# A change to a kernel

A Trainium2 kernel in raw Bass. Each change is traced through the code before it is run; then its result is given, and at the end why.

## The inputs

From the reference program:

~~~python
D_MODEL = 1024
BATCH = 1
SEQ = 2048
DEPTH = 1
D_MIX = D_MODEL
DN_WIDTH = D_MIX // 2
DN_HEADS = 4
DN_HEAD_DIM = DN_WIDTH // DN_HEADS
DN_CONV = 4
DN_CHUNK = 64
CF_WIDTH = D_MIX - DN_WIDTH
CF_KERNEL = 31
IN_COLS = 4 * DN_WIDTH + 2 * DN_HEADS + 2 * CF_WIDTH
N_GROUPS = 8
EXPERTS_PER_GROUP = 8
N_EXPERTS = N_GROUPS * EXPERTS_PER_GROUP
TOP_K = 2
D_EXPERT = D_MODEL // 2
MOE_BLOCK = 128
EPS = 1e-6
N_MOD = 6
kernel_name = "hybrid_deltanet_conformer_hmoe_block"
F32 = jnp.float32
_drawn_inputs = setup_inputs
def setup_inputs(seed: int = 0) -> dict:
    key = jax.random.key(seed)
    ks = jax.random.split(key, 32)
    L, D = DEPTH, D_MODEL
    nrm = lambda k, shape, s: jax.random.normal(k, shape, F32) * s
    gain = lambda k, shape: 1.0 + 0.02 * jax.random.normal(k, shape, F32)
    dt = jnp.exp(jax.random.uniform(ks[7], (L, DN_HEADS), F32) * (math.log(0.1) - math.log(1e-3)) + math.log(1e-3))
    return {
        "x": nrm(ks[0], (BATCH, SEQ, D), 1.0),
        "c": nrm(ks[1], (BATCH, D), 1.0),
        "w_ada": nrm(ks[2], (L, D, N_MOD * D), 0.5 * D ** -0.5),
        "b_ada": nrm(ks[3], (L, N_MOD * D), 0.02),
        "norm_pre_mix": gain(ks[4], (L, D)),
        "norm_post_mix": gain(ks[5], (L, D)),
        "w_in": nrm(ks[6], (L, D, IN_COLS), D ** -0.5),
        "dn_conv_w": nrm(ks[8], (L, DN_CONV, 3 * DN_WIDTH), DN_CONV ** -0.5),
        "dn_a_log": jnp.log(jax.random.uniform(ks[9], (L, DN_HEADS), F32, 1.0, 16.0)),
        "dn_dt_bias": dt + jnp.log(-jnp.expm1(-dt)),
        "dn_norm_w": gain(ks[10], (L, DN_HEAD_DIM)),
        "cf_pw1_b": nrm(ks[11], (L, 2 * CF_WIDTH), 0.02),
        "cf_dw_w": nrm(ks[12], (L, CF_KERNEL, CF_WIDTH), CF_KERNEL ** -0.5),
        "cf_dw_b": nrm(ks[13], (L, CF_WIDTH), 0.02),
        "cf_ln_w": gain(ks[14], (L, CF_WIDTH)),
        "cf_ln_b": nrm(ks[15], (L, CF_WIDTH), 0.02),
        "w_out": nrm(ks[16], (L, D_MIX, D), D_MIX ** -0.5),
        "norm_pre_ffn": gain(ks[17], (L, D)),
        "norm_post_ffn": gain(ks[18], (L, D)),
        "w_router_group": nrm(ks[19], (L, D, N_GROUPS), D ** -0.5),
        "b_router_group": nrm(ks[20], (L, N_GROUPS), 0.01),
        "w_router_expert": nrm(ks[21], (L, D, N_EXPERTS), D ** -0.5),
        "b_router_expert": nrm(ks[22], (L, N_EXPERTS), 0.01),
        "w_gate": nrm(ks[23], (L, N_EXPERTS, D, D_EXPERT), D ** -0.5),
        "w_up": nrm(ks[24], (L, N_EXPERTS, D, D_EXPERT), D ** -0.5),
        "w_down": nrm(ks[25], (L, N_EXPERTS, D_EXPERT, D), D_EXPERT ** -0.5),
    }
def setup_inputs(seed=0):
    import zlib
    import numpy as np
    out = dict(_drawn_inputs(seed))
    spreads = {}
    factors = {'cf_ln_b': 2.693, 'norm_post_ffn': 8.0, 'b_router_expert': 2.887}
    for name, (base, spread) in spreads.items():
        noise = np.random.default_rng([zlib.crc32(name.encode()), seed]).standard_normal(out[name].shape)
        drawn = base * np.exp(spread * noise) if base else spread * noise
        out[name] = __import__('jax').numpy.asarray(drawn.astype(out[name].dtype))
    for name, factor in factors.items():
        out[name] = (out[name] * factor).astype(out[name].dtype)
    return out
~~~

## The kernel

This version passes the check below. Parts that the changes do not touch are left out, as marked.

~~~python
import itertools
from contextlib import ExitStack
import numpy as np
import concourse.bass as bass
from concourse import mybir
from concourse.alu_op_type import AluOpType as ALU
P = 128
SEQ, D = 2048, 1024
NCH = SEQ // P
KD = D // P
HEADS, HD = 4, 128
DNW = HEADS * HD
CFW = D - DNW
CFG = CFW // P
DNT, CFT = 4, 31
QKVG = 3 * DNW // P
# ... lines 17 to 20 left out
NG, EPG = 8, 8
NE = NG * EPG
NR = NG + NE
DE = 512
KE = DE // P
EPS = 1e-6
ROOT_D = float(D) ** 0.5
# ... lines 28 to 38 left out
I_STEP = I_SHORT + SHORT
I_COLS = I_STEP + STEPS + 1
INV = LEVELS - 1
FREED = INV - 1
EARLY = NCH - 2
ADA = 6 * D // 512
ADA_FIRST = 4
PT = 32
# ... lines 47 to 53 stand in the diff
FORCED = float(1 << 18)
FIRST_RANK, LAST_RANK = GROUPS, NE - 1
F32, BF16, I32, U32 = mybir.dt.float32, mybir.dt.bfloat16, mybir.dt.int32, mybir.dt.uint32
ACT = mybir.ActivationFunctionType
AXX = mybir.AxisListType.X
CH_C, CH_NPRE, CH_NFFN = 0, KD, 2 * KD
CH_DNW = 3 * KD
CH_CFB = CH_DNW + QKVG * DNT
CH_CFW = CH_CFB + 2 * CFG
CH_DWB = CH_CFW + CFG * CFT
CH_LNW, CH_LNB = CH_DWB + CFG, CH_DWB + 2 * CFG
# ... lines 65 to 70 left out
R_COLS = R_RB + NR
# ... lines 72 to 89 left out
def over_cols(ap, n):
    return ap.unsqueeze(2).to_broadcast([ap.shape[0], ap.shape[1], n])
def over_heads(ap, n):
    return ap.unsqueeze(1).to_broadcast([ap.shape[0], n, ap.shape[1]])
def build_mixer(nc, t, r, dram):
    sems = []
    with ExitStack() as own:
        def sb(name, shape, dt=F32):
            return own.enter_context(nc.sbuf_tensor(name, shape, dt))
# ... lines 99 to 106 left out
        cv, qkvT, mixT = t.late[:, 0:QKVG, :], t.late[:, QKVG:2 * QKVG, :], t.late[:, 2 * QKVG:, :]
        cvf = sb("cvf", [P, CFG, P])
        glut_zn = sb("glut_zn", [P, CFG + HEADS, P])
        glut, zn, zg = glut_zn[:, 0:CFG, :], glut_zn[:, CFG:, :], sb("zg", [P, HEADS, HD])
        small = sb("small", [P, 104])
        h2n = sb("h2n", [P, D])
        sq = cv[:, 0:HEADS, :]
        x1 = sb("x1", [P, D])
# ... lines 115 to 123 left out
        M, S = sb("M", [P, HEADS, P]), sb("S", [P, HEADS, P])
# ... lines 125 to 129 left out
        ssk, eps_k, ssk1, rk, bk, bh, sqk = (ksum[:, 4 * n:4 * n + 4] for n in range(7))
        lnsq = sq[:, 0:CFG, :]
        lnd = cv[:, 2 * HEADS, :]
        csum2, csum = cv[:, HEADS:HEADS + 2, :], cv[:, HEADS + 2, :]
        (ss0, rs0, ss1, rs1, ss2, rs2, v0, v1, v2) = (small[:, n:n + 1] for n in range(9))
        ssn = small[:, 10:14]
        bal, en, e8 = small[:, 26:34], small[:, 34:42], small[:, 42:50]
        l4, sp4, g4 = small[:, 50:54], small[:, 54:58], small[:, 58:62]
# ... lines 138 to 143 stand in the diff
        lnv, lnr = sb("ln_variance", [P, 1]), sb("ln_rstd", [P, 1])
        lgs = sb("lgs", [P, NR])
        adab = sb("ada_bias", [P, 4 * KD])
        cact, selc = sb("c_act", [P, KD]), sb("tile_rows", [P, 1])
        wa = [t.wout[:, 4 * u:4 * u + 4, :].rearrange("p a (b c) -> p (a b) c", c=512) for u in range(2)]
        wa += [t.win[:, :, 2 * DNW:3 * DNW], t.win[:, :, COL_Z:COL_Z + DNW]]
        pb = [h2n[:, 512 * u:512 * u + 512] for u in range(2)]
        bias, barow = x1[:, 0:512], x1[0:2 * KD, 512:512 + P]
        def ps(name, shape):
            return own.enter_context(nc.psum_tensor(name, shape, F32))
        wide = ps("wide_ps", [P, D])
        pj = [ps("pj0_ps", [P, 4, P]), ps("pj1_ps", [P, 4, P])]
# ... lines 156 to 159 left out
        pjf = [bank[:].rearrange("p a b -> p (a b)") for bank in pj]
        wideT = wide[:].rearrange("p (k c) -> p k c", k=KD)
        ada_part, ada_sum = wide[:, 0:512], wide[:, 512:1024]
        e_cn, e_col, e_rows, e_ids = pjf[1][:, 0:NE], pjf[1][0:NE, NE:NE + 1], pjf[1][:, P:P + 2 * NE], pjf[1][0:1, 2 * P:2 * P + 2]
        m_ssq, m_gate = misc[:, 0:8], misc[:, 8:16]
        m_mean, m_lnr, m_lg, m_var = misc[:, 128:256], misc[:, 256:384], misc[:, 384:384 + NR], misc[:, 40:41]
# ... lines 166 to 194 left out
        (xr_loaded, mix_ps, mix_ss, mix_var, mix_rstd, mix_normed, x1_ready, x1_ss, x1_var, x1_rstd,
         h2n_ready, x1_out, h2n_out, h2T_ps, h2T_ready, lg_ps, lg_ready, lg_out, o_den, consts_set) = map(sem, (
            "xr_loaded", "mix_ps", "mix_ss", "mix_var", "mix_rstd", "mix_normed", "x1_ready", "x1_ss",
            "x1_var", "x1_rstd", "h2n_ready", "x1_out", "h2n_out", "h2T_ps", "h2T_ready", "lg_ps",
            "lg_ready", "lg_out", "o_den", "consts_set"))
        inverse_step = sem("inverse_step")
        choice_step, early_in = sem("choice_step"), sem("early_logits_in")
        params_in, rows_in, late_in, bias_in, vector_once, tensor_once, scalar_once = map(sem, (
# ... lines 203 to 210 stand in the diff
        wout_in = [sem("w_out_in0"), sem("w_out_in1")]
        ada_ps, part_read, sum_ps, sum_read, g2_out = map(sem, (
            "ada_ps", "ada_part_read", "ada_sum_ps", "ada_sum_read", "g2_out"))
        ident = t.cst[:, C_ID, :]
        identb = t.cst[:, C_LV + LEVELS - 1, 0:BK]
        strict = t.cst[:, C_LV + LEVELS - 1, BK:P]
        def kept_of(l):
            return over_heads(t.cst[:, C_LV + l, 0:BK], HEADS)
        xd = dram["x"].rearrange("(n p) d -> n p d", p=P)
        x1d = dram["x1"].rearrange("(n p) d -> n p d", p=P)
        h2d = dram["h2"].rearrange("(n p) d -> n p d", p=P)
# ... lines 222 to 228 left out
            return n if n < ADA_FIRST else n % 2
        block = own.enter_context(nc.Block())
        @block.sync
        def _(sp):
            def load_x(j):
                sp.wait_ge(xnT_ps, j)
                sp.dma_start(xin[:], chunk(xd, j)).then_inc(x_loaded, 16)
            def load_xr(i):
# ... lines 237 to 242 stand in the diff
                sp.dma_start(chunk(x1d, i), x1[:]).then_inc(x1_out, 16)
                sp.wait_ge(h2n_ready, i + 1)
                sp.dma_start(chunk(h2d, i), h2n[:]).then_inc(h2n_out, 16)
                if isinstance(i, int) and i >= EARLY:
                    return
                sp.wait_ge(lg_ready, i + 1)
                sp.dma_start(chunk(dram["lg"], i), lgs[:]).then_inc(lg_out, 16)
            def load_ada(n):
# ... lines 251 to 267 left out
            for n in range(ADA_FIRST, ADA):
                load_ada(n)
            for u in range(2):
                sp.wait_ge(ada_ps, ADA - 1 + u)
                sp.dma_start(t.wout[:, 4 * u:4 * u + 4, :], dram["w_out"][:, 4 * u:4 * u + 4, :]).then_inc(wout_in[u], 16)
            sp.wait_ge(sum_read, ADA)
            sp.dma_start(dram["g2"], h2n[0:1, :]).then_inc(g2_out, 16)
# ... lines 275 to 281 left out
            sp.dma_start(t.c.lg[:, 0:EARLY, :], dram["lg"][0:EARLY].rearrange("t p e -> p t e")).then_inc(early_in, 16)
# ... lines 283 to 292 left out
            sp.wait_ge(*ONCE["first_ready"])
# ... lines 294 to 302 left out
        def _(pe):
            def ada(n):
                u, biased = slot_of(n), n // 2 in (2, 5)
                pe.wait_ge(wa_in[u], 16 if n < ADA_FIRST else 16 * (n // 2))
                pe.wait_ge(*ONCE["c_silu"])
                pe.wait_ge(part_read, n)
                for k in range(KD):
                    col = k % (P // PT) * PT
                    mm = pe.matmul(ada_part[col:col + PT, :], cact[:, k:k + 1].to_broadcast([P, PT]), wa[u][:, k, :],
                                   start=(k < P // PT), stop=(k >= P // PT and not (biased and col == 0)))
                if biased:
                    pe.wait_ge(bias_in, 16)
                    mm = pe.matmul(ada_part[0:PT, :], ident[:, n:n + 1].to_broadcast([P, PT]), bias, start=False, stop=True)
                mm.then_inc(ada_ps, 1)
            def ada_total(n):
                pe.wait_ge(part_read, n + 1)
                pe.wait_ge(sum_read, n)
                pe.wait_ge(*ONCE["selc_set"])
                pe.wait_ge(*ONCE["adab_set"])
                m, u = n // 2, n % 2
                if m < 2:
                    for k in range(4):
                        mm = pe.matmul(ada_sum[:, k:k + 1], pb[u][:, k * P:(k + 1) * P], selc[:], start=True, stop=True)
                elif m in (3, 4):
                    for k in range(KD):
                        mm = pe.matmul(ada_sum[rows(u), k:k + 1], pb[u].rearrange("p (q k) -> p k q", k=KD)[:, k, :],
                                       selc[:], start=True, stop=True)
                else:
                    mm = pe.matmul(ada_sum, selc[:].to_broadcast([P, P]), pb[u], start=True, stop=True)
                mm.then_inc(sum_ps, 1)
            def front_transposes(j):
# ... lines 334 to 336 left out
                for k in range(KD):
                    mm = pe.transpose(pj[1 - k // 4][:, k % 4, :], xin[:, k * P:(k + 1) * P], ident)
                mm.then_inc(xnT_ps, 1)
            def project(j, first, last):
                for g in range(first, last):
                    col, bank, written, reader, same = ITEMS[g // 4]
                    if isinstance(j, int) and j == 0 and g % 4 == 0:
# ... lines 344 to 348 left out
                    for k in range(KD):
                        mm = pe.matmul(pj[bank][:, g % 4, :], t.win[:, k, col + (g % 4) * P:col + (g % 4 + 1) * P],
# ... lines 351 to 353 left out
            def project_z(j, part):
                if isinstance(j, int) and j == 0:
# ... lines 356 to 517 left out
            def project_cf(i, begin, end):
                pe.wait_ge(cf_ready, i + 1)
                pe.wait_ge(mix_normed, i)
                for half, k in [(half, k) for half in range(2) for k in range(HEADS, KD)][begin:end]:
                    pe.matmul(wide[:, half * 512:(half + 1) * 512], mixT[:, k, :],
                              t.wout[:, k, half * 512:(half + 1) * 512], start=(k == HEADS), stop=False)
            def project_out(i, first, last):
                if first:
                    pe.wait_ge(cf_ready, i + 1)
                    pe.wait_ge(h2T_ready, i)
                else:
                    pe.wait_ge(oT_ready, i + 1)
# ... lines 530 to 535 stand in the diff
                                       t.wout[:, k, half * 512:(half + 1) * 512], start=(k == HEADS), stop=(k == HEADS - 1))
# ... lines 537 to 544 stand in the diff
            def router(i, lns, rows_T=mixT):
                pe.wait_ge(h2T_ready, i + 1)
                pe.wait_ge(cfn_ready, lns)
                for k in range(KD):
                    if isinstance(i, int) and i == NCH - 1 and k == KD // 2:
                        pe.wait_ge(*ONCE["h2T_late"])
# ... lines 551 to 562 stand in the diff
                    if n < ADA:
                        ada(n)
            BESIDE = (2, 2, 1, 1, 1, 1)
            def turn(i, before, front, ahead):
                j = i + 1
                if not (isinstance(i, int) and i == 0):
                    keys(i)
                ada_turn(i, 7)
# ... lines 571 to 588 left out
                for l, groups in enumerate(BESIDE):
# ... lines 590 to 593 left out
                    if l < 3:
                        ada_turn(i, 10 + l)
                    if l == 1:
                        ln_var(i)
                    if l == 2:
                        ln_spread(i)
                    if front:
                        project(j, done, done + groups)
# ... lines 602 to 607 stand in the diff
                last_n(i)
                if front:
                    project(j, 19, 20)
                new_values(i)
                if front:
                    project_z(j, 0)
                state_and_output(i)
                if front:
# ... lines 616 to 623 left out
            def filled(n, wide_cols=False):
                for _ in range(n):
                    if wide_cols:
                        pe.matmul(pjf[0], ident, t.cst[:, C_UI:C_UI + 4, :], start=True, stop=True)
                    else:
                        pe.matmul(pj[0][:, 0, :], ident, t.cst[:, C_UI, :], start=True, stop=True)
            def early_counts():
                pe.wait_ge(*ONCE["early_tot"])
# ... lines 632 to 634 left out
            def first_rows():
                pe.wait_ge(*ONCE["picked"])
                for n in range(2):
                    pe.matmul(e_rows[:, n * NE:(n + 1) * NE], first_at[0:NE, n:n + 1].to_broadcast([NE, P]),
# ... lines 639 to 641 left out
            def last_turn(i):
# ... lines 643 to 646 left out
                filled(10)
                keys_on_state(i)
                first_transposes(i)
                filled(3)
                eliminate(i, 0)
                ln_mean(i)
                filled(3)
                eliminate(i, 1)
                filled(3)
                eliminate(i, 2)
                filled(3)
                eliminate(i, 3)
                ln_var(i)
                filled(3)
                eliminate(i, 4)
                filled(2)
# ... lines 663 to 665 left out
                last_p(i)
                last_n(i)
                new_values(i)
                output_alone(i)
                project_cf(i, 0, 6)
                head_transposes(i)
                project_cf(i, 6, 8)
                project_out(i, 0, HEADS)
# ... lines 674 to 682 stand in the diff
            pe.wait_ge(rows_in, 96)
            pe.matmul(ada_sum[:, 0:2 * KD], barow, ident[0:2 * KD, 0:2 * KD], start=True, stop=True).then_inc(tensor_once, 1)
            ada(0)
            front_transposes(0)
            ada(1)
            ada_total(0)
            ada(2)
            ada_total(1)
# ... lines 691 to 713 left out
        def _(act):
# ... lines 715 to 718 left out
            def front_hT(j, first=0, last=KD):
                act.wait_ge(xnT_ps, j + 1)
                act.wait_ge(z_ps, j)
                for k in range(first, last):
                    ins = act.activation(hT[:, k, :], pj[1 - k // 4][:, k % 4, :], ACT.Identity, bias=t.B1[:, k:k + 1],
                                         scale=t.A1[:, k:k + 1])
                if last == KD:
                    ins.then_inc(hT_ready, 1)
            def front_glu_a(j):
                act.wait_ge(cfa_ps, j + 1)
                act.wait_ge(halo_cf, j + 1)
                for g in range(CFG):
                    ins = act.activation(cfpre[:, g, CFT - 1:], pj[1][:, g, :], ACT.Identity, bias=t.halfb[:, g:g + 1], scale=0.5)
                ins.then_inc(cfa_evac, 1)
            def front_glu_b(j):
                act.wait_ge(cfb_ps, j + 1)
                act.wait_ge(glu_done, j)
                for g in range(CFG):
                    ins = act.activation(glut[:, g, :], pj[0][:, g, :], ACT.Tanh,
                                         bias=t.halfb[:, CFG + g:CFG + g + 1], scale=0.5)
                ins.then_inc(cfb_evac, 1)
            def front_qkv(j, n, written, evac):
# ... lines 741 to 743 left out
                bank = pj[1 - n % 2]
# ... lines 745 to 753 left out
            def front_gates(j):
# ... lines 755 to 758 left out
                act.activation(l4, e8[:, 4:8], ACT.Ln, bias=1.0).then_inc(ba_ln, 1)
# ... lines 760 to 787 left out
            def ln_act(i, first=0, last=CFG, routed=None):
                act.wait_ge(cfn_ready, i + 1)
                act.wait_ge(lg_ps, i if routed is None else routed)
                for g in range(first, last):
                    ins = act.activation(mixT[:, HEADS + g, :], xc[:, g, :], ACT.Silu,
                                         bias=t.chp[:, CH_LNB + g:CH_LNB + g + 1],
                                         scale=t.chp[:, CH_LNW + g:CH_LNW + g + 1])
# ... lines 795 to 813 left out
            def last_p_evac(i):
                act.wait_ge(p6_ps, i + 1)
                act.wait_ge(n6_ps, i)
                act.activation(P6[rows(1), :, :], b5[rows(1), 0:2, :].rearrange("p a (b c) -> p (a b) c", b=2),
                               ACT.Copy, scale=-1.0).then_inc(p6_ready, 1)
# ... lines 819 to 824 left out
            def heads(i):
                act.wait_ge(oT_ps, i + 1)
                act.copy(mixT[:, 0:HEADS, :], b7[:]).then_inc(oT_ready, 1)
            def mix_squares(i):
                act.wait_ge(mix_ps, i + 1)
                act.activation(junk[:], wide[:], ACT.Square, accum_out=ss1).then_inc(mix_ss, 1)
            def x1_squares(i):
                act.wait_ge(x1_ready, i + 1)
                act.activation(junk[:], x1[:], ACT.Square, accum_out=ss2).then_inc(x1_ss, 1)
# ... lines 834 to 856 stand in the diff
                key_squares(i)
                mix_squares(i - 1)
                first_evac(i)
                level_evac(i, 0)
                level_evac(i, 1)
                ln_square(i)
                level_evac(i, 2)
                x1_squares(i - 1)
# ... lines 865 to 883 left out
            def ada_turn(i, n):
                if isinstance(i, int) and i == 0:
                    ada_evac(n)
            def turn(i, before, front, ahead):
# ... lines 888 to 902 left out
                if before:
                    h2(i - 1)
# ... lines 905 to 935 left out
            def row(a, n):
                return dram["rows"][:, a:a + n].to_broadcast([P, n])
# ... lines 938 to 943 left out
            act.dma_start(t.rbias[:], row(R_RB, NR)).then_inc(rows_in, 16)
            act.wait_ge(*ONCE["bias_cleared"])
            act.dma_start(bias[0:ADA, :], dram["rows"][0, R_ADA:R_ADA + 6 * D].rearrange("(n c) -> n c", n=ADA)).then_inc(bias_in, 16)
# ... lines 947 to 954 left out
            act.wait_ge(sum_read, 3)
            front_hT(0, 0, KD // 2)
            ada_evac(3)
            act.wait_ge(sum_read, ADA_FIRST)
            front_hT(0, KD // 2, KD)
            act.dma_start(t.G1[:], row(R_NPM, D)).then_inc(late_in, 16)
            act.dma_start(t.wr[:], dram["w_r"]).then_inc(late_in, 16)
            act.wait_ge(*ONCE["params_set"])
# ... lines 963 to 967 left out
            front_qkv(0, 2, v_ps, v_evac)
            qkv(0)
            front_z(0)
            ada_evac(4)
            front_gates(0)
            front_hT(1)
            ada_evac(5)
# ... lines 975 to 980 stand in the diff
            last_turn(NCH - 1)
        @block.gpsimd
        def _(pool):
            def rsqrt_row(src, mid, dst, after, var, done, j):
                pool.wait_ge(after, j + 1)
                pool.tensor_tensor(mid, src, eps_d, ALU.add).then_inc(var, 1)
                pool.wait_ge(var, j + 1)
                pool.tensor_tensor(dst, mid, hp[:, 0:1], ALU.pow).then_inc(done, 1)
            def front_rstd(j):
                pool.wait_ge(xn_ready, j)
                rsqrt_row(ss0, v0, rs0, x_ss, x_var, x_rstd, j)
# ... lines 992 to 1048 left out
            def ln_rstd(i):
# ... lines 1050 to 1053 left out
                pool.tensor_tensor(lnd, ident, lnr[:].to_broadcast([P, P]), ALU.mult).then_inc(lnd_ready, 1)
# ... lines 1055 to 1074 left out
            pool.wait_ge(*ONCE["masks_set"])
            def turn(i, before, front, ahead):
                j = i + 1
                key_norms(i)
                if before:
                    rsqrt_row(ss1, v1, rs1, mix_ss, mix_var, mix_rstd, i - 1)
                key_scales(i)
                if before:
                    rsqrt_row(ss2, v2, rs2, x1_ss, x1_var, x1_rstd, i - 1)
# ... lines 1084 to 1096 left out
            def last_turn(i):
                key_norms(i)
                key_scales(i)
                rsqrt_row(ss1, v1, rs1, mix_ss, mix_var, mix_rstd, i - 1)
                first_gv(i)
                channel_sum(i)
                square_sum(i)
                rsqrt_row(ss2, v2, rs2, x1_ss, x1_var, x1_rstd, i - 1)
# ... lines 1105 to 1111 stand in the diff
            front_gU(0)
            front_z(0)
            front_EU(0)
            turn(0, False, True, True)
            with pool.Fori(1, NCH - 2) as i:
                turn(i, True, True, True)
            turn(NCH - 2, True, True, False)
            last_turn(NCH - 1)
        @block.vector
        def _(dve):
            def front_xn(j):
                dve.wait_ge(x_rstd, j + 1)
                dve.wait_ge(x_ss, j + 1)
                dve.tensor_scalar(xin[:], xin[:], rs0, ROOT_D, ALU.mult, ALU.mult).then_inc(xn_ready, 1)
# ... lines 1126 to 1238 left out
            def level_v(i, l):
                dve.wait_ge(el_ps, i * INV + l)
                dve.tensor_tensor(V[:].rearrange("p (b s) c -> p b s c", b=2),
                                  b56[:, :, 4 * BK:6 * BK].rearrange("p b (s c) -> p b s c", s=2),
                                  t.cst[:, C_LV + l, 0:BK].unsqueeze(1).unsqueeze(1).to_broadcast([P, 2, 2, BK]),
# ... lines 1244 to 1253 left out
                dve.wait_ge(x_ready, i + 1)
                dve.tensor_tensor(o2[:], o1[:], o1[:], ALU.mult).then_inc(o2_ready, 1)
                dve.wait_ge(o2_ready, i + 1)
                dve.tensor_reduce(oss, o2[:], AXX, ALU.add).then_inc(o_ss, 1)
            def gate(i):
                dve.wait_ge(o_rs, i + 1)
                dve.tensor_tensor(o1[:], o1[:], over_cols(orr, P), ALU.mult).then_inc(o_scaled, 1)
                dve.wait_ge(z_ready, i + 1)
# ... lines 1262 to 1289 stand in the diff
                ins.then_inc(choice_step, 1)
                dve.wait_ge(choice_step, choices[0])
            o2_ready, o_scaled = sem("o2_ready"), sem("o_scaled")
            def ada_read(n):
                dve.wait_ge(sum_ps, n + 1)
                m, u = n // 2, n % 2
                half, r = slice(4 * u, 4 * u + 4), rows(u)
                if m == 0:
                    ins = dve.tensor_tensor(t.B1[:, half], ada_sum[:, 0:4], adab[:, half], ALU.add)
                elif m == 1:
                    dve.tensor_tensor(t.A1[:, half], ada_sum[:, 0:4], adab[:, KD + 4 * u:KD + 4 * u + 4], ALU.add).then_inc(vector_once, 1)
                    dve.wait_ge(*ONCE[f"scale1_{u}"])
                    ins = dve.scalar_tensor_tensor(t.A1[:, half], t.A1[:, half], 1.0,
                                                   t.chp[:, CH_NPRE + 4 * u:CH_NPRE + 4 * u + 4], ALU.add, ALU.mult)
                elif m == 2:
                    dve.wait_ge(late_in, 32)
                    part = t.G1[:, 512 * u:512 * u + 512]
                    ins = dve.scalar_tensor_tensor(part, part, ROOT_D, ada_sum, ALU.mult, ALU.mult)
                elif m == 3:
                    ins = dve.tensor_tensor(t.B2[r, :], ada_sum[r, 0:KD], adab[r, 2 * KD:3 * KD], ALU.add)
                elif m == 4:
                    dve.tensor_tensor(t.A2[r, :], ada_sum[r, 0:KD], adab[r, 3 * KD:4 * KD],
                                      ALU.add).then_inc(vector_once, 1)
                    dve.wait_ge(*ONCE[f"scale2_{u}"])
                    ins = dve.scalar_tensor_tensor(t.A2[r, :], t.A2[r, :], 1.0, t.chp[r, CH_NFFN:CH_NFFN + KD],
                                                   ALU.add, ALU.mult)
                else:
                    ins = dve.tensor_copy(pb[u][0:1, :], ada_sum[0:1, :])
                ins.then_inc(sum_read, 1)
            def ada_turn(i, n):
                if isinstance(i, int) and i == 0:
                    ada_read(n)
            def turn(i, before, front, ahead):
# ... lines 1323 to 1327 left out
                if before:
                    post(i - 1)
                scaled_values(i)
                cf_rounds(i, FIRST_LATE if isinstance(i, int) and i == 0 else LATE, CFT)
# ... lines 1332 to 1334 left out
                if before:
                    h2(i - 1)
# ... lines 1337 to 1344 left out
                    cf_rounds(j, 0, 1)
                for l in range(1, INV):
                    level_v(i, l)
                    if l < 4:
                        ada_turn(i, 8 + l)
                    if l == 2:
                        ln_eps(i)
                    if l == 3:
# ... lines 1353 to 1358 stand in the diff
                    front_xn(i + 2)
                if front:
                    dn_conv(j, 0, q_evac)
                    dn_conv(j, 1, k_evac)
                if not ahead:
                    cf_rounds(j, 16, 19)
                new_state(i)
                output(i)
# ... lines 1367 to 1374 left out
            def pick_first():
                dve.wait_ge(*ONCE["early_ps"])
# ... lines 1377 to 1381 left out
                dve.tensor_scalar(first_at[0:NE, :], first_pick[0:NE, :], first_rank[0:NE, :], None, ALU.is_equal).then_inc(vector_once, 1)
            def place_first():
                dve.wait_ge(*ONCE["picked_ps"])
                dve.wait_ge(*ONCE["picked"])
                dve.tensor_copy(r.first[:], e_ids).then_inc(vector_once, 1)
                dve.scalar_tensor_tensor(t.keyrow_at, e_rows[:, 0:NE], FORCED, t.rkc[:, 0:NE], ALU.mult, ALU.add)
                chosen(dve.scalar_tensor_tensor(t.keycol_at[0:NE, :], first_at[0:NE, 0:1], FORCED, t.rkc[0:NE, 2 * NE:], ALU.mult, ALU.add))
                dve.scalar_tensor_tensor(t.keyrow_at, e_rows[:, NE:2 * NE], -FORCED, t.keyrow_at, ALU.mult, ALU.add)
                dve.scalar_tensor_tensor(t.keycol_at[0:NE, :], first_at[0:NE, 1:2], -FORCED, t.keycol_at[0:NE, :], ALU.mult, ALU.add)
# ... lines 1391 to 1397 stand in the diff
                scaled_values(i)
                cf_rounds(i, LAST_LATE, CFT)
                scores(i)
                state_output(i)
                state_values(i)
                level_v(i, 1)
                post_scaled(i - 1)
                level_v(i, 2)
                ln_center(i)
                level_v(i, 3)
                post_added(i - 1)
                level_v(i, 4)
                ln_eps(i)
                level_v(i, 5)
                ln_scale(i)
                h2(i - 1)
                early = slice(0, EARLY)
                dve.wait_ge(early_in, 32)
                choose_group(dve, chosen, t.c, early)
                output(i)
# ... lines 1418 to 1430 stand in the diff
            dve.wait_ge(params_in, 32)
            dve.tensor_reduce(selc[:], ident[:, 0:P:PT], AXX, ALU.add).then_inc(vector_once, 1)
            for l in range(INV):
                dve.tensor_copy(t.cst[rows(1), C_LV + l, 0:BK], t.cst[rows(1), C_LV + l, BK:P])
            dve.tensor_copy(strict[rows(0), :], t.cst[rows(0), C_US, 0:BK])
            dve.tensor_copy(strict[rows(1), :], t.cst[rows(1), C_US, BK:P])
            dve.tensor_copy(t.cst[rows(0), C_LV + LEVELS - 1, 0:BK], t.cst[rows(0), C_ID, 0:BK])
            dve.tensor_copy(t.cst[rows(1), C_LV + LEVELS - 1, 0:BK], t.cst[rows(1), C_ID, BK:P]).then_inc(vector_once, 1)
            dve.wait_ge(*ONCE["masks_placed"])
            dve.tensor_copy(DN0[:, :, BK:P], over_heads(identb, HEADS))
            kept = t.cst[:, C_LV:C_LV + INV, 0:BK]
            dve.tensor_tensor(kept, over_heads(identb, INV), kept, ALU.subtract).then_inc(vector_once, 1)
            front_xn(0)
            dve.tensor_scalar(t.halfb[:], t.chp[:, CH_CFB:CH_CFB + 2 * CFG], 0.5, None, ALU.mult)
            dve.wait_ge(*ONCE["adab_ps"])
            dve.tensor_copy(adab[:, 0:2 * KD], ada_sum[:, 0:2 * KD]).then_inc(vector_once, 1)
            dve.wait_ge(*ONCE["adab_set"])
# ... lines 1448 to 1452 left out
            dve.wait_ge(*ONCE["decay_exp"])
            dve.tensor_scalar(t.nega[:], t.gaterow[:, 0:HEADS], -1.0, None, ALU.mult).then_inc(vector_once, 1)
            for n in range(1, ADA_FIRST):
                ada_read(n)
            dve.wait_ge(*ONCE["params_set"])
# ... lines 1458 to 1467 left out
            dn_conv(0, 2, v_evac)
            cf_rounds(0, 8, 10)
            front_ba(0)
            cf_rounds(0, 10, 13)
            front_g(0)
            ada_read(4)
            cf_rounds(0, 13, 16)
# ... lines 1475 to 1480 stand in the diff
            turn(NCH - 2, True, True, False)
            last_turn(NCH - 1)
    nc.clear_and_free_semaphores(sems)
    nc.all_engine_barrier()
MATS = ("w_gate", "w_up", "w_down")
def weights_of(dram, m, expert):
    w = dram[MATS[m]][bass.ds(expert, 1)]
# ... lines 1488 to 1498 left out
def routing_programs(r, t, dram):
    def sem(name):
        return t.ctx.enter_context(t.nc.semaphore(name))
    big, small = [0], [0]
# ... lines 1503 to 1515 left out
    def in_row(*shape, dt=F32):
        return view(r.G2, small, shape, dt)
# ... lines 1518 to 1567 left out
    def route_gpsimd(pool):
# ... lines 1569 to 1571 left out
        for row, (narrow, half, wide) in ((widths, (QB, HB, P - QB)), (recips, (128.0, 64.0, 128.0 / 3)), (least, (1.0, 1.0, 1.0)),
                                          (lane_of, (AT_WIDTH, 2 * AT_WIDTH, 3 * AT_WIDTH + AT_ROW))):
            long, short = in_groups(row)
            pool.memset(long[:, :, 0], float(wide))
# ... lines 1576 to 1602 left out
        pool.indirect_dma_start(out=r.xg[:], out_offset=None, in_=dram["h2"],
                                in_offset=bass.IndirectOffsetOnAxis(ap=r.tok[:, 0:1], axis=0),
                                bounds_check=SEQ - 1, oob_is_err=False).then_inc(r.x_in, 16)
    def route_scalar(act):
# ... lines 1607 to 1612 left out
        for a, places in enumerate(ACT_AT):
            own_turns = [(a * len(places) + m, PIECE * a + n) for m, n in enumerate(places)]
            for m, n in own_turns:
                act.activation(away[:, m, :], srow[:], ACT.Abs, bias=stepf[:, n // NCH, n % NCH:n % NCH + 1],
                               scale=-1.0).then_inc(step_away, 1)
            for m, n in own_turns:
                act.wait_ge(step_away, m + 1)
                act.activation(stepoh[:, n, :], away[:, m, :], ACT.Relu, bias=idf[:, n // NCH, n % NCH:n % NCH + 1],
                               scale=negid[:, n // NCH, n % NCH:n % NCH + 1]).then_inc(step_act, 1)
    def route_tensor(pe):
# ... lines 1623 to 1628 left out
        pe.matmul(nr, ncol[0:NE, :].to_broadcast([NE, P]), perm[0:NE, :], start=True, stop=True)
# ... lines 1630 to 1642 left out
        for n in range(BUSY_TABLE):
# ... lines 1644 to 1654 left out
        for n in range(BUSY_FIRST):
            pe.matmul(busy[:], t.cst[:, C_ID, :], t.cst[:, C_UI:C_UI + 4, :], start=True, stop=True)
    def route_vector(dve):
# ... lines 1658 to 1728 left out
        then(dve.tensor_tensor(W.rearrange("p t e g -> p t g e"), V[:],
                               ohg.unsqueeze(3).to_broadcast([P, NCH, NG, EPG]), ALU.mult))
# ... lines 1731 to 1777 left out
def build_experts_and_combine(nc, r, t, dram):
    with ExitStack() as own:
        def sb(name, shape, dt=F32):
            return own.enter_context(nc.sbuf_tensor(name, shape, dt))
# ... lines 1782 to 1812 left out
        x1 = [home[:, n, :] for home in x1_homes for n in range(home.shape[1])]
# ... lines 1814 to 1822 left out
        x1d = dram["x1"].rearrange("(n p) d -> p n d", p=P)
# ... lines 1824 to 1835 left out
        def _(sp):
# ... lines 1837 to 1873 left out
            sp.dma_start(G2[:], dram["g2"].to_broadcast([P, D])).then_inc(g2_in, 16)
            sp.dma_start(npf, dram["rows"][:, R_NPF:R_NPF + D].to_broadcast([P, D])).then_inc(g2_in, 16)
# ... lines 1876 to 1887 left out
        def _(pool):
# ... lines 1889 to 1891 left out
            def gather(s):
# ... lines 1893 to 1897 left out
                pool.indirect_dma_start(out=xg[:], out_offset=None, in_=dram["h2"],
# ... lines 1899 to 1926 left out
        def _(pe):
# ... lines 1928 to 1947 left out
            def hid_transposes(s):
                pe.wait_ge(hid_ready, s + 1)
                pe.wait_ge(hidT_ready, 2 * s)
                hv = hs[:].rearrange("p (q k) -> p k q", k=KE)
                for k in range(KE):
                    mm = pe.transpose(hp[:, k, :], hv[:, k, :], ident)
# ... lines 1954 to 1970 left out
            for n in range(BUSY_ROWS):
# ... lines 1972 to 1992 left out
            for n in range(BUSY_LAST):
# ... lines 1994 to 2006 left out
        def _(act):
            def x_evac(s):
                act.wait_ge(xT_ps, 2 * (s + 1))
                act.wait_ge(up_done, s)
                for k in range(KD):
                    ins = act.activation(xT[:, k, :], xp[k // 4][:, k % 4, :], ACT.Identity,
                                         bias=t.B2[:, k:k + 1], scale=t.A2[:, k:k + 1])
                ins.then_inc(xT_ready, 1)
            def x_evac_first():
                act.wait_ge(xT_ps, 1)
                for k in range(KD // 2):
                    ins = act.activation(xT[:, k, :], xp[0][:, k, :], ACT.Identity, bias=t.B2[:, k:k + 1], scale=t.A2[:, k:k + 1])
# ... lines 2019 to 2042 left out
            def weigh(a):
                for k in range(2):
                    act.activation(diags[a % 4][k], ident, ACT.Identity, scale=r.wts[:, ON_PE[a], k:k + 1]).then_inc(diag_set, 1)
            def weigh_row(b):
                n = IN_ROWS[b]
                act.wait_ge(y_in[n], 16)
                act.activation(yy[n][:, 0, :], yy[n][:, 0, :], ACT.Identity, scale=r.wts[:, n, 0:1]).then_inc(weighted, 1)
# ... lines 2050 to 2068 left out
        def _(dve):
            route_vector(dve)
            dve.wait_ge(xT_ps, 2)
            for k in range(KD // 2, KD):
                ins = dve.tensor_scalar(xT[:, k, :], xp[1][:, k % 4, :], t.A2[:, k:k + 1], t.B2[:, k:k + 1], ALU.mult, ALU.add)
# ... lines 2074 to 2084 left out
            dve.scalar_tensor_tensor(G2[:], G2[:], ROOT_D, npf, ALU.mult, ALU.mult).then_inc(g2_scaled, 1)
# ... lines 2086 to 2097 left out
            for n in range(NCH):
# ... lines 2099 to 2105 left out
                dve.scalar_tensor_tensor(yy[n][:, 0, :], yy[n][:, 1, :], crs[:, n:n + 1], x1[n], ALU.mult,
# ... lines 2107 to 2109 left out
def row_tiles(scratch, *sizes):
    ends = list(itertools.accumulate(sizes))
    assert ends[-1] <= EARLY * NR
    return [scratch[:, end - n:end] for n, end in zip(sizes, ends)]
def choice_tiles(scratch):
# ... lines 2115 to 2127 left out
    c.lg = part(NCH, NR)
# ... lines 2129 to 2140 left out
def choose_group(dve, then, c, at, shifted=None):
    n = at.stop - at.start
    G = c.lg[:, at, 0:NG]
    E = c.lg[:, at, NG:NR].rearrange("p t (g e) -> p t g e", g=NG)
    then(dve.tensor_reduce(c.gm[:, at], G, AXX, ALU.max))
    ins = dve.tensor_tensor(c.ge[:, at], G, over_cols(c.gm[:, at], NG), ALU.subtract)
# ... lines 2147 to 2149 left out
    then(dve.tensor_tensor(c.W[:, at].rearrange("p t e g -> p t g e"), E,
                           c.ohg[:, at].unsqueeze(3).to_broadcast([P, n, NG, EPG]), ALU.mult))
    then(dve.tensor_reduce(c.sel[:, at], c.W[:, at], AXX, ALU.add))
def choose_experts(dve, then, c, at, gap_ready=None):
# ... lines 2154 to 2159 left out
    ins = dve.tensor_tensor(c.ew[:, at], c.m2[:, at], c.m1[:, at], ALU.subtract)
# ... lines 2161 to 2163 left out
    then(dve.tensor_tensor(c.W[:, at], c.ohg[:, at].unsqueeze(3).to_broadcast([P, n, NG, EPG]),
                           c.sel2[:, at].unsqueeze(2).to_broadcast([P, n, NG, EPG]), ALU.mult))
def build(nc, dram):
    with ExitStack() as ctx:
        def sb(where, name, shape, dt=F32):
            return where.enter_context(nc.sbuf_tensor(name, shape, dt))
# ... lines 2170 to 2172 left out
        t.A2, t.B2 = sb(ctx, "A2", [P, KD]), sb(ctx, "B2", [P, KD])
# ... lines 2174 to 2183 left out
        r.longdn = [t.home[:, 2 * KD * DE:SLOT].rearrange("p (k f) -> p k f", f=D)]
        r.shortgu = slots[:, :, 0:2 * KD * DE].rearrange("p v (k f) -> p v k f", f=DE)
        r.shortdn = slots[:, :, 2 * KD * DE:].rearrange("p v (k f) -> p v k f", f=D)
        with ExitStack() as mix:
            t.A1, t.B1 = sb(mix, "A1", [P, KD]), sb(mix, "B1", [P, KD])
            t.chp = sb(mix, "chp", [P, CH_COLS])
            t.G1 = sb(mix, "G1", [P, D])
            t.dnn = sb(mix, "dnn", [P, HD])
# ... lines 2192 to 2197 stand in the diff
            t.late = t.home[:, WIN_COLS + WOUT_COLS:].rearrange("p (g c) -> p g c", c=P)
            build_mixer(nc, t, r, dram)
        r.ids, r.tok, r.wts = t.c.ids.bitcast(U32), t.c.tok.bitcast(U32), t.c.wts
        r.info = sb(ctx, "info", [1, I_COLS], I32)
        for n, signals in zip(("gate", "up", "down"), r.long_in):
            signals.append(ctx.enter_context(nc.semaphore(f"long_{n}1")))
        r.cleared, r.gcol_set, r.x_in = (ctx.enter_context(nc.semaphore(n)) for n in ("xg_cleared", "gather_rows_set", "x_in"))
        with ExitStack() as wts:
# ... lines 2206 to 2224 left out
def kernel(**inputs):
# ... lines 2226 to 2239 left out
    w_r = np.concatenate([a["w_router_group"][0], a["w_router_expert"][0]], axis=1).reshape(P, KD, NR)
# ... lines 2241 to 2250 left out
    for n, shape, dt in (("x1", (SEQ, D), F32), ("h2", (SEQ, D), F32), ("y", (2 * SEQ, D), F32),
                         ("lg", (NCH, P, NR), F32), ("g2", (1, D), F32), ("table", (P * (STEPS + 2), 1), U32)):
# ... lines 2253 to 2257 left out
~~~

## The check

Each version is built for the chip and then run in the instruction-level simulator with its race detector on. The run must end, and the outputs must be finite and agree with the reference within bounds. A version can fail by a data race, a semaphore race, a deadlock, NaN or inf, wrong values, a read of memory that it has not written, or a refusal by the build. The simulator fills memory that was never written with NaN and refuses most reads of bytes that still belong to an earlier tile.

## Change 1, to the kernel above

~~~diff
--- before.py
+++ after.py
@@ -47,7 +47,7 @@
 RANK_BITS, STEP_BITS, WIDTH_BITS = 11, 7, 2
 AT_STEP, AT_WIDTH, AT_ROW = 1 << RANK_BITS, 1 << (RANK_BITS + STEP_BITS), 1 << (RANK_BITS + STEP_BITS + WIDTH_BITS)
 FREE_ROW = 1 << 14
-BUSY_TABLE, BUSY_FIRST, BUSY_ROWS, BUSY_LAST = 8, 5, 2, 10
+BUSY_TABLE, BUSY_FIRST, BUSY_ROWS, BUSY_LAST = 8, 5, 1, 10
 SCRATCH = "Internal"
 WIN_COLS, WOUT_COLS, LATE_COLS = KD * IN_COLS, KD * D, 2 * QKVG * P + KD * P
 SLOT = 3 * KD * DE
@@ -138,6 +138,7 @@
         beta, ex = small[:, 62:66], small[:, 70:78]
         oss, orr = small[:, 82:86], small[:, 86:90]
         eps_d = small[:, 90:91]
+        v2_last, rs2_last = small[:, 91:92], small[:, 92:93]
         bar = small[:, 96:104]
         hp = sb("half_pow", [P, 8])
         scr = sb("scr", [P, 4])
@@ -203,8 +204,8 @@
             "params_in", "rows_in", "late_params_in", "bias_in", "vector_once", "tensor_once", "scalar_once"))
         ONCE = {name: (signal, n + 1) for signal, names in (
             (vector_once, ("bias_cleared", "selc_set", "masks_placed", "masks_set", "adab_set", "params_set", "scale1_0", "scale1_1",
-                           "scale2_0", "scale2_1", "early_tot", "picked", "first_ready", "h2T_late")),
-            (tensor_once, ("adab_ps", "early_ps", "picked_ps")), (scalar_once, ("c_silu", "decay_exp")))
+                           "scale2_0", "scale2_1", "router_set", "early_tot", "picked", "first_ready", "h2T_late")),
+            (tensor_once, ("adab_ps", "shift_ps", "early_ps", "picked_ps")), (scalar_once, ("c_silu", "decay_exp")))
             for n, name in enumerate(names)}
         wa_in = [sem(f"w_ada_in{n}") for n in range(ADA_FIRST)]
         win_in = [sem(f"w_in_in{n}") for n in range(6)]
@@ -237,6 +238,7 @@
                 sp.wait_ge(x1_out, 16 * i)
                 sp.wait_ge(x1_rstd, i)
                 sp.wait_ge(h2n_ready, i)
+                sp.wait_ge(h2T_ps, i)
                 sp.dma_start(x1[:], chunk(xd, i)).then_inc(xr_loaded, 16)
             def stores(i):
                 sp.wait_ge(x1_ready, i + 1)
@@ -530,6 +532,7 @@
                 if isinstance(i, int) and i == 0:
                     pe.wait_ge(wout_in[1 if first else 0], 16)
                     pe.wait_ge(sum_read, ADA)
+                    pe.wait_ge(*ONCE["router_set"])
                 for half in range(2):
                     for k in range(first, last):
                         mm = pe.matmul(wide[:, half * 512:(half + 1) * 512], mixT[:, k, :],
@@ -537,8 +540,8 @@
                 if not first:
                     mm.then_inc(mix_ps, 1)
             def router_transposes(i):
-                pe.wait_ge(h2n_ready, i + 1)
-                hv = h2n[:].rearrange("p (q k) -> p k q", k=KD)
+                pe.wait_ge(x1_ready, i + 1)
+                hv = x1[:].rearrange("p (q k) -> p k q", k=KD)
                 for k in range(KD):
                     mm = pe.transpose(wideT[:, k, :], hv[:, k, :], ident)
                 mm.then_inc(h2T_ps, 1)
@@ -551,12 +554,17 @@
                     mm = pe.matmul(m_lg, rows_T[:, k, :], t.wr[:, k, :], start=(k == 0), stop=(k == KD - 1))
                 mm.then_inc(lg_ps, 1)
             def router_transposes_aside(i):
-                pe.wait_ge(h2n_ready, i + 1)
+                pe.wait_ge(x1_ready, i + 1)
                 pe.wait_ge(z_evac, NCH)
-                hv = h2n[:].rearrange("p (q k) -> p k q", k=KD)
+                hv = x1[:].rearrange("p (q k) -> p k q", k=KD)
                 for k in range(KD):
                     mm = pe.transpose(pj[k // 4][:, k % 4, :], hv[:, k, :], ident)
                 mm.then_inc(h2T_ps, 1)
+            def shift_logits():
+                pe.wait_ge(sum_read, ADA)
+                for k in range(KD):
+                    mm = pe.matmul(ada_sum[:, 0:NR], t.B2[:, k:k + 1].to_broadcast([P, P]), t.wr[:, k, :], start=(k == 0), stop=(k == KD - 1))
+                mm.then_inc(tensor_once, 1)
             def ada_turn(i, n):
                 if isinstance(i, int) and i == 0:
                     ada_total(n - 1)
@@ -602,6 +610,8 @@
                     done += groups
                     if before and l == 2:
                         router(i - 1, i + 1)
+                    if isinstance(i, int) and i == 0 and l == 4:
+                        shift_logits()
                 last_p(i)
                 if front:
                     project(j, 18, 19)
@@ -674,9 +684,8 @@
                 early_counts()
                 router(i - 1, i + 1, glut_zn)
                 first_rows()
-                filled(2, True)
                 router_transposes(i)
-                filled(2, True)
+                filled(4)
                 router(i, i + 1)
             pe.wait_ge(params_in, 32)
             pe.wait_ge(consts_set, 1)
@@ -834,23 +843,20 @@
             def h2(i, first=0, last=KD):
                 act.wait_ge(h2T_ps, i + 1)
                 for k in range(first, last):
-                    ins = act.activation(mixT[:, k, :], wideT[:, k, :], ACT.Identity, bias=t.B2[:, k:k + 1],
-                                         scale=t.A2[:, k:k + 1])
+                    ins = act.activation(mixT[:, k, :], wideT[:, k, :], ACT.Identity, scale=t.A2d[:, k:k + 1])
                 if last == KD:
                     ins.then_inc(h2T_ready, 1)
             def h2_half(i):
                 act.wait_ge(h2T_ps, i + 1)
                 for k in range(KD // 2):
-                    ins = act.activation(mixT[:, k, :], wideT[:, k, :], ACT.Identity, bias=t.B2[:, k:k + 1],
-                                         scale=t.A2[:, k:k + 1])
+                    ins = act.activation(mixT[:, k, :], wideT[:, k, :], ACT.Identity, scale=t.A2d[:, k:k + 1])
                 ins.then_inc(h2T_ready, 1)
             def h2_aside(i, first, last):
                 act.wait_ge(h2T_ps, i + 1)
                 act.wait_ge(glu_done, NCH)
                 act.wait_ge(z_ready, NCH)
                 for k in range(first, last):
-                    ins = act.activation(glut_zn[:, k, :], pj[k // 4][:, k % 4, :], ACT.Identity, bias=t.B2[:, k:k + 1],
-                                         scale=t.A2[:, k:k + 1])
+                    ins = act.activation(glut_zn[:, k, :], pj[k // 4][:, k % 4, :], ACT.Identity, scale=t.A2d[:, k:k + 1])
                 if last == KD:
                     ins.then_inc(h2T_ready, 1)
             def last_turn(i):
@@ -975,6 +981,7 @@
             front_decays(0)
             turn(0, False, True, True)
             act.wait_ge(sum_read, ADA)
+            act.wait_ge(*ONCE["router_set"])
             with act.Fori(1, NCH - 2) as i:
                 turn(i, True, True, True)
             turn(NCH - 2, True, True, False)
@@ -1105,7 +1112,7 @@
                 ln_rstd(i)
                 head_rstd(i)
                 rsqrt_row(ss1, v1, rs1, mix_ss, mix_var, mix_rstd, i)
-                rsqrt_row(ss2, v2, rs2, x1_ss, x1_var, x1_rstd, i)
+                rsqrt_row(ss2, v2_last, rs2_last, x1_ss, x1_var, x1_rstd, i)
             front_rstd(0)
             pool.wait_ge(*ONCE["params_set"])
             front_rstd(1)
@@ -1262,28 +1269,35 @@
                 dve.wait_ge(o_scaled, i + 1)
                 dve.tensor_tensor(o1[:], o1[:], zg[:], ALU.mult).then_inc(o_gated, 1)
             def post_scaled(i):
-                dve.wait_ge(mix_rstd, i + 1)
+                dve.wait_ge(mix_ps, i + 1)
                 dve.wait_ge(h2n_out, 16 * i)
-                dve.wait_ge(h2T_ps, i)
-                dve.scalar_tensor_tensor(h2n[:], wide[:], rs1, t.G1[:], ALU.mult, ALU.mult).then_inc(mix_normed, 1)
+                dve.tensor_tensor(h2n[:], wide[:], t.G1[:], ALU.mult).then_inc(mix_normed, 1)
             def post_added(i):
                 dve.wait_ge(mix_normed, i + 1)
+                dve.wait_ge(mix_rstd, i + 1)
                 dve.wait_ge(xr_loaded, 16 * (i + 1))
-                dve.tensor_tensor(x1[:], x1[:], h2n[:], ALU.add).then_inc(x1_ready, 1)
+                dve.scalar_tensor_tensor(x1[:], h2n[:], rs1, x1[:], ALU.mult, ALU.add).then_inc(x1_ready, 1)
             def post(i):
                 post_scaled(i)
                 post_added(i)
-            def h2(i):
+            def h2(i, rstd=rs2):
                 dve.wait_ge(x1_rstd, i + 1)
                 dve.wait_ge(x1_ready, i + 1)
-                dve.tensor_scalar(h2n[:], x1[:], rs2, ROOT_D, ALU.mult, ALU.mult).then_inc(h2n_ready, 1)
+                dve.tensor_scalar(h2n[:], x1[:], rstd, ROOT_D, ALU.mult, ALU.mult).then_inc(h2n_ready, 1)
+            def router_parts():
+                dve.wait_ge(*ONCE["shift_ps"])
+                dve.wait_ge(sum_read, ADA)
+                dve.tensor_scalar(t.A2d[:], t.A2[:], ROOT_D, None, ALU.mult)
+                dve.tensor_tensor(t.rbias[:], t.rbias[:], ada_sum[:, 0:NR], ALU.add).then_inc(vector_once, 1)
             def logits(i):
                 dve.wait_ge(lg_ps, i + 1)
                 dve.wait_ge(lg_out, 16 * i)
-                dve.tensor_tensor(lgs[:], m_lg, t.rbias[:], ALU.add).then_inc(lg_ready, 1)
-            def logits_kept(i):
+                dve.wait_ge(x1_rstd, i + 1)
+                dve.scalar_tensor_tensor(lgs[:], m_lg, rs2, t.rbias[:], ALU.mult, ALU.add).then_inc(lg_ready, 1)
+            def logits_kept(i, rstd):
                 dve.wait_ge(lg_ps, i + 1)
-                dve.tensor_tensor(t.c.lg[:, i, :], m_lg, t.rbias[:], ALU.add).then_inc(lg_ready, 1)
+                dve.wait_ge(x1_rstd, i + 1)
+                dve.scalar_tensor_tensor(t.c.lg[:, i, :], m_lg, rstd, t.rbias[:], ALU.mult, ALU.add).then_inc(lg_ready, 1)
             choices = [0]
             def chosen(ins):
                 choices[0] += 1
@@ -1353,6 +1367,8 @@
                         ln_scale(i)
                     if l == 4 and before:
                         logits(i - 1)
+                    if l == 5 and isinstance(i, int) and i == 0:
+                        router_parts()
                     if front:
                         cf_rounds(j, ROUNDS[l - 1], ROUNDS[l])
                 if ahead:
@@ -1391,7 +1407,7 @@
             def h2_half(i):
                 dve.wait_ge(h2T_ps, i + 1)
                 for k in range(KD // 2, KD):
-                    ins = dve.tensor_scalar(mixT[:, k, :], wideT[:, k, :], t.A2[:, k:k + 1], t.B2[:, k:k + 1], ALU.mult, ALU.add)
+                    ins = dve.tensor_scalar(mixT[:, k, :], wideT[:, k, :], t.A2d[:, k:k + 1], None, ALU.mult)
                 ins.then_inc(vector_once, 1)
             def last_turn(i):
                 keys(i)
@@ -1418,13 +1434,14 @@
                 gate(i)
                 choose_experts(dve, chosen, t.c, early)
                 dve.tensor_reduce(t.c.tot, t.c.W[:, early].rearrange("p t g e -> p (g e) t"), AXX, ALU.add).then_inc(vector_once, 1)
+                post_scaled(i)
                 pick_first()
-                post(i)
+                post_added(i)
                 place_first()
-                logits_kept(i - 1)
-                h2(i)
                 h2_half(i)
-                logits_kept(i)
+                logits_kept(i - 1, rs2)
+                h2(i, rs2_last)
+                logits_kept(i, rs2_last)
             LATE, FIRST_LATE, LAST_LATE = 27, 20, 30
             ROUNDS = (1, 5, 8, 12, 14, 16)
             dve.memset(bias, 0.0).then_inc(vector_once, 1)
@@ -1475,6 +1492,7 @@
             ada_read(5)
             cf_rounds(0, 16, FIRST_LATE)
             turn(0, False, True, True)
+            dve.wait_ge(*ONCE["router_set"])
             dve.wait_ge(g2_out, 16)
             with dve.Fori(1, NCH - 2) as i:
                 turn(i, True, True, True)
@@ -2192,6 +2210,7 @@
             t.gaterow, t.babias = sb(mix, "gaterow", [P, 2 * HEADS]), sb(mix, "babias", [P, 2 * HEADS])
             t.nega, t.halfb = sb(mix, "nega", [P, HEADS]), sb(mix, "halfb", [P, 2 * CFG])
             t.rbias = sb(mix, "rbias", [P, NR])
+            t.A2d = sb(mix, "A2_root_d", [P, KD])
             t.wr = sb(mix, "wr", [P, KD, NR])
             t.win = t.home[:, 0:WIN_COLS].rearrange("p (k c) -> p k c", k=KD)
             t.wout = t.home[:, WIN_COLS:WIN_COLS + WOUT_COLS].rearrange("p (k c) -> p k c", k=KD)
~~~

### Trace

1. Hunks in order.
 - `BUSY_ROWS` goes from 2 to 1, in a filler loop.
 - New names `v2_last, rs2_last` are `small` columns 91 and 92.
 - `ONCE` gains `router_set` (vector_once) and `shift_ps` (tensor_once).
 - `load_xr` gains a wait on `h2T_ps`.
 - `project_out` at i == 0 gains a wait on `router_set`.
 - `router_transposes` and its aside form read `x1` after `x1_ready`, not `h2n` after `h2n_ready`.
 - `shift_logits` is new: PE writes `ada_sum[:, 0:NR]`, in the second bank of `wide`.
 - `filled(2, True)` around the last transposes becomes one `filled(4)` after them.
 - ACT `h2`, `h2_half` and `h2_aside` scale by `t.A2d` with no bias.
 - ACT waits on `router_set` before its loop.
 - Pool's last `rsqrt_row` writes the two new columns.
 - `post_scaled` loses its `mix_rstd` and `h2T_ps` waits and waits on `mix_ps`; `post_added` applies `rs1`.
 - `router_parts` is new, and `logits` and `logits_kept` apply rs2.
 - DVE's `last_turn` is reordered.
 - `A2d` is allocated, [P, 8].

2. Arithmetic. The old logits were wr·(A2·rs2·ROOT_D·x1 + B2) + rbias. The new ones are rs2·wr·(A2·ROOT_D·x1) + (wr·B2 + rbias). `shift_logits` sums over k and the partitions with `t.B2[:, k:k+1]` broadcast to 128 columns, so every output row holds wr·B2. The two agree.

3. ONCE counts. `scale2_1` is vector_once 10, and `router_set` becomes 11. In turn 0, DVE runs `ada_turn(i, 8 + l)` for l = 1..3, ending with n = 11, then `router_parts` at l == 5, so the eleventh increment is the intended one. On tensor_once, `shift_ps` is 2, after `adab_ps` and before `early_ps`. The numbers match program order.

4. Does turn 0 deadlock? PE's l == 2 pass runs `ada_turn(i, 12)`, hence `ada_total(11)`. DVE's `ada_read(11)` at l == 3 brings `sum_read` to 12 = ADA. PE's `shift_logits` at l == 4 waits for 12, and DVE waits for `shift_ps` at l == 5, after `level_v(i, 5)`. No cycle shows. The call of `project_out(0, HEADS, KD)` is left out.

5. Who wrote the inputs of `shift_logits` and `router_parts`? `sum_read` at 12 covers B2 and A2. For `t.wr`, DVE's m == 2 read waits `late_in` 32, before that `sum_read`. For `t.rbias`, PE waits `rows_in` 96 before `adab_ps`, on which DVE waits. `A2d` is written before the increment of `router_set`, and ACT waits for that before its first `h2`. All are written in time.

6. New columns 91 and 92 lie between `eps_d` at 90 and `bar` at 96. The scalar pointers are fp32 [P, 1], and each new VectorE instruction has at most one PSUM tensor input. The operands are legal.

7. `x1` now has PE as a reader. `load_xr(i)` overwrites it only after `pe`'s transposes: `sp.wait_ge(h2T_ps, i)`. That line closes the reuse.

8. `h2n` no longer has PE as a reader, so dropping `dve.wait_ge(h2T_ps, i)` loses nothing. The store is covered by `dve.wait_ge(h2n_out, 16 * i)`.

9. `wide` after `post_scaled` lost `mix_rstd`: may PE overwrite it while `mix_squares` still reads? `router_transposes` waits `x1_ready`, whose `post_added` waits `mix_rstd`, which follows `mix_ss`. `project_cf` in the last turn waits only `mix_normed` and `cf_ready`. ACT's `mix_squares(i - 1)` is issued ahead of the rest of its mixer work for i on a strict FIFO, but the line that increments `cf_ready` is left out. That wait therefore stays undecided here.

10. A second matter at the same place: ACT's `Square` over `wide[:]` and DVE's `tensor_tensor(h2n[:], wide[:], ...)` now both start from `mix_ps` alone. The Trainium skill, on the PSUM page, counts two engines reading one bank and quadrant together as a collision. Formerly `mix_rstd` put DVE's read after ACT's. On the chip this is an exposed bank conflict; whether the detector reports a read against a read is not shown.

11. `rs1` and `rs2` reuse. Pool rewrites `rs1` for i after handling `x1_ss` of i - 1, which follows `x1_ready` and so the `post_added` that read it. In a steady turn `logits(i - 1)` reads `rs2` before DVE's `post(i)`, which must finish before `x1_ss` for i. In the last turn the separate `rs2_last` keeps `rs2` for `logits_kept(i - 1, rs2)`. No scalar is overwritten early.

12. The bank of `m_lg` (`misc[:, 384:384 + NR]`), steady turns. There is one copy, written by `router` with `start=(k == 0)`. Take turn 5: `logits(4)` reads it at l == 4. `router(5)` runs in turn 6 and needs `h2T_ready` 6, which needs the transposes of 5, then `x1_ready` 6, then `post_added(5)`. DVE issues that after `logits(4)`. The overwrite is ordered.

13. Now the last turn, i = 15. PE runs `router(14, 16, glut_zn)`, `first_rows()`, `router_transposes(15)`, `filled(4)`, `router(15, 16)`. Both routers write the same `m_lg`. The old DVE order was `post(15)`, `place_first`, `logits_kept(14)`, `h2(15)`, and the transposes waited `h2n_ready` 16. So the read for 14 finished before the transposes, hence before `router(15)`.

14. The new DVE order is `post_added(15)`, `place_first()`, `h2_half(15)`, `logits_kept(14, rs2)`, `h2(15, rs2_last)`, `logits_kept(15, rs2_last)`. The transposes wait only `pe.wait_ge(x1_ready, i + 1)`, satisfied by `post_added(15)`, which is before the read for 14.

15. What else could hold `router(15)`? Its waits are `h2T_ready` 16, `cfn_ready` 16 and, at k == 4, `h2T_late`.
 - `h2T_ready` 16 comes from ACT's `h2_half`, which waits only `h2T_ps` 16.
 - `cfn_ready` 16 was already met for `router(14, 16)`.
 - `h2T_late` is incremented by DVE's own `h2_half`, again before `logits_kept(14)`.
 - None waits `lg_ready` 15, and no other PE instruction printed in that tail does.

16. A run by hand. The transposes raise `h2T_ps` to 16. ACT evacuates k = 0..3 and DVE k = 4..7 side by side. When ACT finishes, PE issues k = 0..3 into `m_lg` with `start` at k = 0. DVE then finishes its half, raising `h2T_late`, and only afterwards issues `scalar_tensor_tensor(t.c.lg[:, 14, :], m_lg, ...)`. PE's k = 4..7 are released at that same moment. PE's write and DVE's read touch the same PSUM columns with nothing between them. Tile 14's logits can also be lost to tile 15's partial sums.

17. Remaining places. `filled(4)` writes `pj[0]`, whose aside rows ACT read before the `h2T_ready` that `router(14)` awaited. `h2_half` splits ACT and DVE over the two banks of `wide`. Neither adds a fault.

18. Weighing. The `m_lg` overwrite in the last turn is unordered on every schedule, a write against a read in one PSUM bank. The double read of `wide` is reached earlier in time but may not be reported; it falls in the same class. Wrong logits for tile 14 would be a consequence. The forecast is a data race report.

Verdict before the run: it fails with a data race (chance of passing: 5 in 100).

### Result

The version failed with a data race.

~~~text
PsumBankConflict: PSUM bank conflict (core 0): DVE READ(wide_ps) and the earlier Activation READ(wide_ps) both use PSUM bank 0, partitions 0-31, and nothing orders them: the earlier instruction is Activation instruction #120 and engine DVE is only synchronized with Activation instructions through #114.
Prior Instruction I-2553 : ACT Activation wait:S[mix_ps]>=R[Activation_Activation___fori_2536_i_snap_2539] out=[dt.bfloat16@junk_set:[[1024, 128], [1, 1024]], dt.float32@small_set+2:[[104, 128], [1, 1]]] in=[dt.float32@wide_ps_set:[[1024, 128], [1, 1024]], 0, 1, 0] func=ActivationFunctionType.Square  update:S[mix_ss]++1
Current Instruction I-3823 : DVE TensorTensor wait:S[h2n_out]>=R[DVE_tmp_3820] out=[dt.float32@h2n_set:[[1024, 128], [1, 1024]]] in=[dt.float32@wide_ps_set:[[1024, 128], [1, 1024]], dt.float32@G1_set:[[1024, 128], [1, 1024]]] op=AluOpType.mult  update:S[mix_normed]++1
~~~

## Trying a fix

Step 10 found it: I-2553, `mix_squares`, and I-3823, `post_scaled`, both read `wide_ps` bank 0; DVE knows Activation through #114, not #120. `post_scaled` must wait for `mix_ss`, keeping `rs1` deferred. Steps 13 to 16 need PE held for `lg_ready` before the last `router`.

~~~diff
--- before.py
+++ after.py
@@ -687,4 +687,5 @@
                 router_transposes(i)
                 filled(4)
+                pe.wait_ge(lg_ready, i)
                 router(i, i + 1)
             pe.wait_ge(params_in, 32)
@@ -1270,5 +1271,5 @@
                 dve.tensor_tensor(o1[:], o1[:], zg[:], ALU.mult).then_inc(o_gated, 1)
             def post_scaled(i):
-                dve.wait_ge(mix_ps, i + 1)
+                dve.wait_ge(mix_ss, i + 1)
                 dve.wait_ge(h2n_out, 16 * i)
                 dve.tensor_tensor(h2n[:], wide[:], t.G1[:], ALU.mult).then_inc(mix_normed, 1)
~~~

`mix_ss` rises after ACT's read, and ACT itself waited for `mix_ps`, so both dependencies are covered. The fifteenth `lg_ready` comes from `logits_kept(14)`, which needs only transposes PE issued before the new wait, so no cycle appears. `project_cf` in the last turn also gains order through `mix_normed`. The remaining risk is a conflict involving left-out lines, especially the last turn's ACT order; passing is favoured. Chance of passing: 86 in 100.

The patched version passed the check.

The run bears out `mix_ss` as enough order for the reported pair. The `lg_ready` wait closes the `m_lg` overwrite by the code, but no run tested either hunk alone, and the patched version was not run on a chip. Both cure, and `rs1` stays deferred. Given up: the last `router` can no longer start beside DVE's `h2_half`.

"needs only transposes" is false: `logits_kept` also waits for `lg_ps` and `x1_rstd`. No cycle follows, since PE issues `router(14)` before the new wait and DVE's `h2(14)` has already waited for the same count of `x1_rstd`.

## Why change 1 failed

The Trainium skill's PSUM page gives the deciding rule: two engines must not use one bank and quadrant together, reads against reads included.

The earlier kernel was protected by `dve.wait_ge(mix_rstd, i + 1)` in `post_scaled`. Pool's `rsqrt_row` reaches `mix_rstd` after `mix_ss`, which the `Square` increments.

On a chip, overlapping reads raise `PSUM_COLLISION` and mostly return wrong data, as that page measured. This kernel was not run there.

The trace in hindsight. The forecast was right, but the trace put first a fault that the run did not report. Step 10 found the reported pair; steps 13 to 16 led with `m_lg`.

Step 18 left open whether the pair of reads would be reported; that pair was the report.

Step 8 is false in "`h2n` no longer has PE as a reader": `ada_total` still reads it through `pb`. Its conclusion holds, since `project_out(0)` waits for `sum_read` at ADA and so those reads come before the first `post_scaled`.

The `m_lg` race follows from the printed lines, but no run reported it or tested it alone.

Step 9's doubt rested on a left-out line; in the patched version `mix_normed` itself follows `mix_ss`.

To carry over. When a wait on a PSUM reader is moved or replaced by an earlier one, list every other engine that the new semaphore releases onto the same bank and quadrant, readers included, and check that a wait still orders them.
